# A change to a kernel

A Trainium2 kernel in Tile for eight cores. Each change is traced through the code before it is run; then its result is given, and at the end why.

## The inputs

From the reference program:

~~~python
D_MODEL = 1024
BATCH = 1
SEQ = 512
DEPTH = 1
N_HEADS = 8
HEAD_DIM = 64
ATTN_WIDTH = N_HEADS * HEAD_DIM
MOBA_BLOCK = 256
MOBA_TOPK = 3
Q_CHUNK = 128
POOL_WINDOWS = (2, 4, 8, 16)
N_POOL_GROUPS = len(POOL_WINDOWS)
POOL_WIDTH = D_MODEL // 2
POOL_GROUP_IN = POOL_WIDTH // N_POOL_GROUPS
POOL_GROUP_OUT = D_MODEL // N_POOL_GROUPS
N_BRANCHES = 2
IN_PROJ_WIDTH = 3 * ATTN_WIDTH + POOL_WIDTH + N_BRANCHES * D_MODEL
N_EXPERT_GROUPS = 4
EXPERTS_PER_GROUP = 8
N_EXPERTS = N_EXPERT_GROUPS * EXPERTS_PER_GROUP
TOP_K_INNER = 2
EXPERT_HIDDEN = 256
N_ADA = 6
EPS = 1e-6
kernel_name = "hybrid_moba_pool_hiermoe_adaln"
_drawn_inputs = setup_float32
def setup_float32(seed: int = 0) -> dict:
    key = jax.random.key(0)
    ks = jax.random.split(key, 24)
    f32 = jnp.float32
    L, D = DEPTH, D_MODEL
    def nrm(k, shape, s):
        return jax.random.normal(k, shape, f32) * s
    return {
        "x": nrm(ks[0], (BATCH, SEQ, D), 1.0),
        "c": nrm(ks[1], (BATCH, D), 1.0),
        "w_ada": nrm(ks[2], (L, D, N_ADA * D), 0.5 * D ** -0.5),
        "b_ada": nrm(ks[3], (L, N_ADA * D), 0.01),
        "norm1": 1.0 + nrm(ks[4], (L, D), 0.05),
        "w_in": nrm(ks[5], (L, D, IN_PROJ_WIDTH), D ** -0.5),
        "q_norm": 1.0 + nrm(ks[6], (L, HEAD_DIM), 0.05),
        "k_norm": 1.0 + nrm(ks[7], (L, HEAD_DIM), 0.05),
        "w_attn_up": nrm(ks[8], (L, ATTN_WIDTH, D), ATTN_WIDTH ** -0.5),
        "w_pool": nrm(ks[9], (L, N_POOL_GROUPS, POOL_GROUP_IN, POOL_GROUP_OUT), POOL_GROUP_IN ** -0.5),
        "pool_scale": 1.0 + nrm(ks[10], (L, D), 0.1),
        "w_out": nrm(ks[11], (L, D, D), D ** -0.5),
        "norm2": 1.0 + nrm(ks[12], (L, D), 0.05),
        "w_router_g": nrm(ks[13], (L, D, N_EXPERT_GROUPS), D ** -0.5),
        "b_router_g": nrm(ks[14], (L, N_EXPERT_GROUPS), 0.01),
        "w_router_e": nrm(ks[15], (L, D, N_EXPERTS), D ** -0.5),
        "b_router_e": nrm(ks[16], (L, N_EXPERTS), 0.01),
        "w1": nrm(ks[17], (L, N_EXPERT_GROUPS, EXPERTS_PER_GROUP, D, EXPERT_HIDDEN), D ** -0.5),
        "w3": nrm(ks[18], (L, N_EXPERT_GROUPS, EXPERTS_PER_GROUP, D, EXPERT_HIDDEN), D ** -0.5),
        "w2": nrm(ks[19], (L, N_EXPERT_GROUPS, EXPERTS_PER_GROUP, EXPERT_HIDDEN, D), EXPERT_HIDDEN ** -0.5),
    }
def setup_float32(seed=0):
    import zlib
    import numpy as np
    out = dict(_drawn_inputs(seed))
    spreads = {}
    factors = {'b_ada': 4.5,
     'norm1': 5.324,
     'q_norm': 8.0,
     'k_norm': 8.0,
     'pool_scale': 3.319,
     'norm2': 3.939,
     'b_router_g': 8.0,
     'b_router_e': 8.0}
    for name, (base, spread) in spreads.items():
        noise = np.random.default_rng([zlib.crc32(name.encode()), seed]).standard_normal(out[name].shape)
        drawn = base * np.exp(spread * noise) if base else spread * noise
        out[name] = __import__('jax').numpy.asarray(drawn.astype(out[name].dtype))
    for name, factor in factors.items():
        out[name] = (out[name] * factor).astype(out[name].dtype)
    return out
def setup_inputs():
    return {k: jnp.asarray(v).astype(jnp.bfloat16) for k, v in setup_float32(0).items()}
~~~

## The kernel

This version passes the check below. Parts that the changes do not touch are left out, as marked.

~~~python
import numpy as np
import ml_dtypes
from concourse import mybir
import concourse.bass as bass
F = mybir.dt.float32
BF = mybir.dt.bfloat16
FR = mybir.dt.float32r
H = mybir.dt.float16
ET = mybir.EngineType
U32 = mybir.dt.uint32
ALU = mybir.AluOpType
ACT = mybir.ActivationFunctionType
AX = mybir.AxisListType
ALL = [list(range(8))]
EIGHT = ("core_a", "core_b", "hbm")
EPS = 1e-6
NEG = -1e30
SLOTS = 64
def input_shard_spec():
    grp = ("core_a", "core_b")
    return {
        "w_ada": (None, EIGHT, None),
        "c": (None, EIGHT),
        "w_pool": (None, grp, None, "hbm"),
        "w1": (None, grp, "hbm", None, None),
        "w3": (None, grp, "hbm", None, None),
        "w2": (None, grp, "hbm", None, None),
    }
def _consts():
# ... lines 30 to 55 left out
    return cb.astype(ml_dtypes.bfloat16), cf, tab
def kernel(tc, ins, outs):
    nc = tc.nc
    cbn, cfn, tabn = _consts()
    cb_d = nc.inline_tensor(cbn, name="kc_cb")
    cf_d = nc.inline_tensor(cfn, name="kc_cf")
    tab_d = nc.inline_tensor(tabn, name="kc_tab")
    with tc.sbuf_pool(name="sb", bufs=1) as sb, tc.psum_pool(name="ps", bufs=8) as pp, \
            tc.sbuf_pool(name="mx", bufs=1) as mxp:
        _body(tc, ins, outs, sb, pp, mxp, cb_d, cf_d, tab_d)
def _body(tc, ins, outs, sb, pp, mxp, cb_d, cf_d, tab_d):
    nc = tc.nc
    V, S, G, T, SY = nc.vector, nc.scalar, nc.gpsimd, nc.tensor, nc.sync
    out = outs[0]
    HAND = {ET.PE, ET.Activation, ET.DVE, ET.SP, ET.Pool}
    def st(shape, dt, name, **kw):
        return sb.tile(shape, dt, name=name, **kw)
    def after(a, b):
        tc.add_manual_dep(a.ins, b.ins.name,
                          mybir.DependencyInfo(mybir.DependencyClass.Sync, mybir.DependencyReason.DATA), reason="pace")
    def bank(shape=(128, 512), dt=F, name="bank"):
        return pp.tile(list(shape), dt, name=name, tag="b")
    def bcast(dst, src, pattern, n=None):
        kw = {"repeat": pattern} if " S p" not in pattern.split("->")[0] and "S" not in pattern.split("->")[0] else {"rearrange": pattern}
        with tc.collective(replica_groups=ALL, shared_outs=[dst], sems=1) as cc:
            (recv,) = cc.sems
            inc = cc.remote_dma_broadcast_einops(dst, src, remote_sem=recv, **kw)
            cc.wait_inc(recv, inc, acquire=[dst])
    def warm(n, src, first=None):
        d = bank(name="warm")
        for i in range(n):
            m = T.matmul(d[:], src[:, 0:128], src[:, 0:512], start=True, stop=True)
            if first is not None and i == 0:
                after(m, first)
    ROW = [128, 8, 64]
    kept = {}
    with tc.manual_schedule(engines=HAND):
        pools = _early(**locals())
    _dense(nc, tc, V, S, G, T, SY, st, mxp, bank, bcast, **kept)
    for p in pools:
        p.__exit__(None, None, None)
def _early(tc, ins, outs, sb, pp, mxp, cb_d, cf_d, tab_d, nc, V, S, G, T, SY, out, HAND, st, after, bank, bcast, ROW, warm, kept):
    ea = tc.sbuf_pool(name="ea", bufs=1)
    eap = ea.__enter__()
    e1 = tc.sbuf_pool(name="e1", bufs=1)
    e1p = e1.__enter__()
    def et(shape, dt, name, **kw):
        return eap.tile(shape, dt, name=name, **kw)
    S.preload_act_table_set("natural_log_exp_and_others")
    vecs = et([128, 128], BF, "vecs")
    V.memset(vecs[:], 0.0)
    ccol = st([128, 1], BF, "ccol")
    SY.dma_start(out=ccol[:], in_=ins["c"][0, :].rearrange("(p o) -> p o", o=1))
    wada = e1p.tile([128, 2048], BF, name="wada", offset=0)
    SY.dma_start(out=wada[:, 0:1024], in_=ins["w_ada"][0, :, 0:1024])
    SY.dma_start(out=wada[:, 1024:2048], in_=ins["w_ada"][0, :, 1024:2048])
    cb = st([128, 896], BF, "cb")
    SY.dma_start(out=cb[:, 0:128], in_=cb_d[:, 0:128])
    xt = e1p.tile([128, 4, 1024], BF, name="xt", offset=4096)
    for i in range(4):
        SY.dma_start(out=xt[:, i, :], in_=ins["x"][0, i * 128:(i + 1) * 128, :])
    eva = st([128, 8, 16], F, "eva")
    evb = st([128, 8, 32], F, "evb")
    ada_cc = tc.collective(replica_groups=ALL, shared_outs=[eva[:]], sems=1)
    cc = ada_cc.__enter__()
    G.dma_start(out=vecs[0:48, :], in_=ins["b_ada"][0, :].rearrange("(a b) -> a b", b=128))
    G.dma_start(out=vecs[48:56, :], in_=ins["norm1"][0, :].rearrange("(a b) -> a b", b=128))
    G.dma_start(out=vecs[56:64, :], in_=ins["norm2"][0, :].rearrange("(a b) -> a b", b=128))
    G.dma_start(out=vecs[64:65, 0:64], in_=ins["q_norm"][:, :])
    G.dma_start(out=vecs[64:65, 64:128], in_=ins["k_norm"][:, :])
    G.dma_start(out=cb[:, 128:896], in_=cb_d[:, 128:896])
    ident = cb[:, 0:128]
    maskS = cb[:, 128:256]
    sel24 = cb[0:24, 256:268]
    sel32 = cb[0:32, 288:304]
    onesb = cb[:, 640:768]
    pid = SY.partition_id()
    p2 = pid >> 1
    epsc = st([128, 1], F, "epsc")
    V.memset(epsc[:], EPS)
    onesf = et([128, 128], F, "onesf")
    V.memset(onesf[:], 1.0)
    hb = e1p.tile([128, 128], F, name="hb", offset=24576)
    V.memset(hb[:], 0.0)
    V.memset(hb[0:64, 0:64], 1.0 / 64)
    V.memset(hb[64:128, 64:128], 1.0 / 64)
    onesH = et([128, 128], FR, "onesH")
    ones1 = st([128, 2], FR, "ones1")
    V.tensor_copy(onesH[:], hb[:])
    V.tensor_copy(ones1[:], onesf[:, 0:2])
    p32 = et([128, 528], F, "p32")
    sbt = et([128, 528], F, "sbt")
    V.memset(p32[:, 0:16], 0.0)
    th = st([128, 1], F, "th")
    S.activation(th[:], ccol[:], ACT.Exp, scale=-1.0)
    V.tensor_scalar(th[:], th[:], 1.0, None, op0=ALU.add)
    V.reciprocal(th[:], th[:])
    ca = st([128, 1], F, "ca")
    V.tensor_tensor(ca[:], th[:], ccol[:], op=ALU.mult)
    chl = st([128, 2], BF, "chl")
    V.tensor_copy(chl[:, 0:1], ca[:])
    V.tensor_tensor(chl[:, 1:2], ca[:], chl[:, 0:1], op=ALU.subtract)
    mod = st([128, 48], F, "mod")
    def ada_mm(wada, c0, c1, nm):
        n = c1 - c0
        ps = bank((128, n, 2), F, "adaps")
        for j in range(n):
            T.matmul(ps[:, j, :], wada[:, j * 128:(j + 1) * 128], chl[:], start=True, stop=True)
        return ps
    def ada_sum(ps, nm):
        part = st([128, ps.shape[1]], F, "part" + nm)
        return part, V.tensor_reduce(part[:], ps[:], axis=AX.X, op=ALU.add)
    def ada_recv(every, c0, c1):
        red = V.tensor_reduce(mod[:, c0:c1], every[:].rearrange("p r f -> p f r"), axis=AX.X, op=ALU.add)
        V.tensor_tensor(mod[:, c0:c1], mod[:, c0:c1], badaT[:, c0:c1], op=ALU.add)
        return red
    adaa = ada_mm(wada, 0, 16, "a")
    parta, reda = ada_sum(adaa, "a")
    inc = cc.remote_dma_broadcast_einops(eva[:], parta[:], remote_sem=cc.sems[0], repeat="R p f -> S p R f")
    cc.wait_inc(cc.sems[0], inc, acquire=[eva[:]])
    ada_cc.__exit__(None, None, None)
    win = et([128, 8, 320], BF, "win")
    wi = ins["w_in"]
    def load_win(off, idx, n, o):
        return SY.dma_start(out=win[:, :, o:o + n], in_=wi[0, :, bass.ds(idx * n + off, n)].rearrange("(k p) n -> p k n", p=128))
    after(load_win(0, pid, 64, 0), reda)
    load_win(512, pid, 64, 64)
    load_win(1024, pid, 64, 128)
    load_win(1536, p2, 128, 192)
    tab = st([128, 24], F, "tab")
    SY.dma_start(out=tab[:], in_=tab_d[bass.ds(pid, 1), :].broadcast_to([128, 24]))
    wpl = st([128, 128], BF, "wpl")
    SY.dma_start(out=wpl[:], in_=ins["w_pool"][0, 0, :, :])
    psb = st([128, 1], BF, "psb")
    SY.dma_start(out=psb[:], in_=ins["pool_scale"][0, bass.ds(pid * 128, 128)].rearrange("(p o) -> p o", o=1))
    xo = e1p.tile([64, 1024], BF, name="xo", offset=24576)
    SY.dma_start(out=xo[:], in_=ins["x"][0, bass.ds(pid * 64, 64), :])
    wadb = e1p.tile([128, 4096], BF, name="wadb", offset=16384)
    for i in range(4):
        SY.dma_start(out=wadb[:, i * 1024:1024 + i * 1024], in_=ins["w_ada"][0, :, 2048 + i * 1024:3072 + i * 1024])
    wg = et([128, 8, 256], FR, "wg")
    gpid = G.partition_id()
    def load_gate(q):
        return G.dma_start(out=wg[:, :, q * 128:(q + 1) * 128],
                           in_=wi[0, :, bass.ds(gpid * 128 + 2048 + 1024 * q, 128)].rearrange("(k p) n -> p k n", p=128))
    wup = mxp.tile([128, 8, 1024], BF, name="wup", offset=0)
    upv = ins["w_attn_up"][0, :, :].rearrange("(h d) n -> d h n", d=64)
    for i in range(8):
        SY.dma_start(out=wup[0:64, i, :], in_=upv[:, i, :])
    wr = st([128, 8, 40], BF, "wr")
    br = st([1, 40], BF, "br")
    V.memset(wr[:], 0.0)
    V.memset(br[:], -3e38)
    SY.dma_start(out=wr[:, :, 0:4], in_=ins["w_router_g"][0, :, :].rearrange("(k p) n -> p k n", p=128))
    SY.dma_start(out=wr[:, :, 8:40], in_=ins["w_router_e"][0, :, :].rearrange("(k p) n -> p k n", p=128))
    SY.dma_start(out=br[:, 0:4], in_=ins["b_router_g"][:, :])
    SY.dma_start(out=br[:, 8:40], in_=ins["b_router_e"][:, :])
    wout = mxp.tile([128, 8, 1024], BF, name="wout", offset=16384)
    wov = ins["w_out"][0, :, :].rearrange("(k p) n -> p k n", p=128)
    for i in range(8):
        for h in range(2):
            SY.dma_start(out=wout[:, i, 512 * h:512 * h + 512], in_=wov[:, i, 512 * h:512 * h + 512])
    cf = st([128, 322], F, "cf")
    SY.dma_start(out=cf[:], in_=cf_d[:, :])
    xps = [bank((128, 2, 512), BF, "xp") for _ in range(4)]
    warm(2, wada)
    for i in range(4):
        for k in range(8):
            T.transpose(xps[k // 2][:, k % 2, i * 128:(i + 1) * 128], xt[:, i, k * 128:(k + 1) * 128], ident)
        if i == 2:
            vps = bank((128, 128), BF, "vps")
            T.transpose(vps[:], vecs[:], ident)
    warm(4, xt[:, 0, :])
    ssq = st([128, 4], F, "ssq")
    junk = e1p.tile([128, 1024], BF, name="junk", offset=12288)
    junk2 = e1p.tile([128, 1024], BF, name="junk2", offset=14336)
    S.activation(junk[:], xt[:, 0, :], ACT.Square, accum_out=ssq[:, 0:1])
    S.activation(junk[:], xt[:, 1, :], ACT.Square, accum_out=ssq[:, 1:2])
    V.scalar_tensor_tensor(junk2[:], xt[:, 2, :], 1.0, xt[:, 2, :], op0=ALU.mult, op1=ALU.mult, accum_out=ssq[:, 2:3])
    S.activation(junk[:], xt[:, 3, :], ACT.Square, accum_out=ssq[:, 3:4])
    vt = st([128, 96], F, "vt")
    V.tensor_copy(vt[:], vps[:, 0:96])
    badaT, n1T, n2T = vt[:, 0:48], vt[:, 48:56], vt[:, 56:64]
    gain = st([128, 1], F, "gain")
    V.tensor_scalar(gain[0:64, :], vt[0:64, 64:65], 0.125, None, op0=ALU.mult)
    V.tensor_copy(gain[64:128, :], vt[64:128, 64:65])
    ada_recv(eva, 0, 16)
    A1 = st([128, 8], F, "A1")
    V.scalar_tensor_tensor(A1[:], mod[:, 8:16], 1.0, n1T, op0=ALU.add, op1=ALU.mult)
    hh = et([128, 8, 512], BF, "hh")
    hl = et([128, 8, 512], BF, "hl")
    B1 = st([128, 8, 2], BF, "B1")
    B1g = st([128, 8, 2], FR, "B1g")
    hr = {}
    def widen(eng, k):
        hr[k] = e1p.tile([128, 512], FR, name="hr%d" % k, offset=2048 * ORD.index(k))
        eng.tensor_tensor(hr[k][:], hh[:, k, :], hl[:, k, :], op=ALU.add)
    rc = st([128, 12], F, "rc")
    rc2 = st([128, 2, 12], BF, "rc2")
    lnr = st([128, 4], F, "lnr")
    qk = bank(name="qk")
    pz = bank(name="pz")
    zbp = None
    rcT = et([24, 128], BF, "rcT")
    rsb = et([128, 512], F, "rsb")
    rib = et([128, 512], F, "rib")
    zb = st([128, 4], F, "zb")
    def zcol(ps, o, k, parts):
        for h in parts:
            T.matmul(ps[:], win[:, k, o:o + 128], h[:, k, :], start=(k == 0 and h is hh), stop=(k == 7 and h is hl),
                     skip_group_check=True)
    def zshift(g, o, n):
        for k in range(8):
            T.matmul(zbp[0:n, g, :], win[:, k, o:o + n], B1[:, k, :], start=(k == 0), stop=(k == 7))
        V.tensor_reduce(zb[0:n, g:g + 1], zbp[0:n, g, :], axis=AX.X, op=ALU.add)
    def rows(dst, r0):
        for i in range(4):
            T.matmul(dst[:, i * 128:(i + 1) * 128], sel24[:, r0 + i:r0 + i + 1].to_broadcast([24, 128]), rcT[:], start=True, stop=True)
    vz = bank((128, 4, 64), F, "vz")
    ORD = (0, 2, 4, 6, 1, 3, 5, 7)
    def vcol(k):
        for h in (hh, hl):
            for i in range(4):
                T.matmul(vz[:, i, :], h[:, k, i * 128:(i + 1) * 128], win[:, k, 128:192], start=(k == 0 and i == 0 and h is hh),
                         stop=(k == 7 and h is hl), skip_group_check=True)
    def hi(ps, o, k):
        T.matmul(ps[:], win[:, k, o:o + 128], hh[:, k, :], start=(k == 0), stop=False, skip_group_check=True)
    def lo(ps, o, k):
        T.matmul(ps[:], win[:, k, o:o + 128], hl[:, k, :], start=False, stop=(k == 7), skip_group_check=True)
    for ki, k in enumerate(ORD):
        xk = xps[k // 2][:, k % 2, :]
        S.activation(hh[:, k, :], xk, ACT.Copy, scale=A1[:, k:k + 1])
        if ki in (2, 5):
            xf = e1p.tile([128, 512], F, name="xf%d" % ki, offset={2: 12288, 5: 14336}[ki])
            S.activation(xf[:], xk, ACT.Copy, scale=A1[:, k:k + 1])
            G.tensor_tensor(hl[:, k, :], xf[:], hh[:, k, :], op=ALU.subtract)
            if ki == 2:
                widen(G, ORD[0])
            else:
                load_gate(0)
                load_gate(1)
                widen(G, ORD[1])
                widen(G, ORD[2])
                widen(G, ORD[3])
                widen(G, ORD[4])
        else:
            V.scalar_tensor_tensor(hl[:, k, :], xk, A1[:, k:k + 1], hh[:, k, :], op0=ALU.mult, op1=ALU.subtract)
        hi(qk, 0, k)
        if ki > 0:
            lo(qk, 0, ORD[ki - 1])
        if 2 < ki < 7:
            vcol(ORD[ki - 3])
        if 4 < ki < 7:
            hi(pz, 192, ORD[ki - 5])
        if ki == 6:
            S.copy(rcT[:], rps[:])
        if ki == 3:
            S.activation(lnr[:], ssq[:], ACT.Ln, scale=1.0 / 1024, bias=epsc[:, 0:1])
            S.activation(rc[:, 0:4], lnr[:], ACT.Exp, scale=-0.5)
            S.activation(rc[:, 4:8], lnr[:], ACT.Exp, scale=0.5)
            V.tensor_copy(B1[:, :, 0:1], mod[:, 0:8].unsqueeze(2))
            V.tensor_tensor(B1[:, :, 1:2], mod[:, 0:8].unsqueeze(2), B1[:, :, 0:1], op=ALU.subtract)
            V.tensor_copy(B1g[:, :, 0:1], mod[:, 0:8].unsqueeze(2))
            V.tensor_tensor(B1g[:, :, 1:2], mod[:, 0:8].unsqueeze(2), B1g[:, :, 0:1], op=ALU.subtract)
            V.tensor_scalar(rc[:, 8:12], ssq[:], EPS / 1024, EPS * EPS, op0=ALU.mult, op1=ALU.add)
            V.tensor_copy(rc2[:, 0, :], rc[:])
            V.tensor_tensor(rc2[:, 1, :], rc[:], rc2[:, 0, :], op=ALU.subtract)
        if ki == 5:
            rps = bank((24, 128), BF, "rps")
            T.transpose(rps[:], rc2[:].rearrange("p a b -> p (a b)"), ident)
    zbp = bank((128, 4, 2), F, "zbp")
    for k in range(8):
        T.matmul(zbp[:, 0, :], win[:, k, 0:128], B1[:, k, :], start=(k == 0), stop=(k == 7))
    V.tensor_reduce(zb[:, 0:1], zbp[:, 0, :], axis=AX.X, op=ALU.add)
    rbp = bank(name="rbp")
    rows(rbp, 4)
    S.copy(rib[:], rbp[:])
    vcol(ORD[4])
    vcol(ORD[5])
    lo(qk, 0, 7)
    qf = et([128, 512], F, "qf")
    qsq = et([128, 512], FR, "qsq")
    rq = et([128, 512], F, "rq")
    qkn = et([128, 512], F, "qkn")
# ... lines 340 to 343 left out
    C = [slice(0, 256), slice(256, 512)]
    msq = [bank((128, 256), F, "msq") for _ in range(2)]
    for a in range(2):
        V.scalar_tensor_tensor(qf[:, C[a]], rib[:, C[a]], zb[:, 0:1], qk[:, C[a]], op0=ALU.mult, op1=ALU.add)
        S.activation(qsq[:, C[a]], qf[:, C[a]], ACT.Square)
    widen(V, ORD[6])
    widen(V, ORD[7])
    def msqmm(a):
        for i in range(2):
            T.matmul(msq[a][:, i * 128:(i + 1) * 128], sel24[:, 8 + 2 * a + i:9 + 2 * a + i].to_broadcast([24, 128]), rcT[:],
                     start=(i == 0), stop=False, skip_group_check=True)
        T.matmul(msq[a][:], onesH[:], qsq[:, C[a]], start=False, stop=True, skip_group_check=True)
    def qnorm(a):
        c = C[a]
        S.activation(rq[:, c], msq[a][:], ACT.Ln)
        S.activation(rq[:, c], rq[:, c], ACT.Exp, scale=-0.5)
        V.scalar_tensor_tensor(qkn[:, c], qf[:, c], gain[:, 0:1], rq[:, c], op0=ALU.mult, op1=ALU.mult)
    def qhi(a):
        c = C[a]
        S.copy(K1[64:128, c], qkn[64:128, c])
        S.copy(Lq[0:64, c], qkn[0:64, c])
        return G.tensor_copy(K1[0:64, c], qkn[64:128, c])
    def qlo(a):
        c = C[a]
        V.tensor_tensor(K2[64:128, c], qkn[64:128, c], K1[64:128, c], op=ALU.subtract)
        V.tensor_tensor(Lq[64:128, c], qkn[0:64, c], Lq[0:64, c], op=ALU.subtract)
        V.tensor_copy(K2[0:64, c], K2[64:128, c])
    rbp2 = bank(name="rbp2")
    vcol(ORD[6])
    vcol(ORD[7])
    rows(rbp2, 0)
    S.copy(rsb[:], rbp2[:])
    msqmm(0)
    msqmm(1)
    for k in ORD[2:]:
        hi(pz, 192, k)
    for k in range(8):
        lo(pz, 192, k)
    lag = nc.values_load(tab[0:1, 0:1].bitcast(mybir.dt.int32), engines=(ET.DVE,), min_val=0, max_val=14)
    qnorm(0)
    qnorm(1)
    qhi(0)
    qlo(0)
    kc = qhi(1)
    widen(G, ORD[5])
    for i in range(4):
        S.activation(vx[:, i, :], vz[:, i, :], ACT.Copy, scale=rc[:, i:i + 1])
    S.preload_act_table_set("exp_and_others")
    for i in range(8):
        after(G.tensor_copy(wup[64:128, i, :], wup[0:64, i, :]), kc)
    qlo(1)
    V.tensor_tensor(p32[:, 16:528], pz[:], rsb[:], op=ALU.mult)
    mneg = st([128, 4], F, "mneg")
    den = st([128, 4], F, "den")
    rden = st([128, 4], F, "rden")
    diag = et([128, 4, 128], F, "diag")
    P = et([128, 1280], F, "P")
    POFF = [0, 128, 384, 768]
    pT = [et([128, 384], FR, "pT0"), et([128, 512], FR, "pT1"), et([128, 384], FR, "pT2")]
    PT = {(0, 0): (0, 0), (0, 1): (0, 128), (1, 1): (0, 256), (0, 2): (1, 0), (0, 3): (1, 128), (1, 2): (1, 256), (1, 3): (1, 384),
          (2, 2): (2, 0), (2, 3): (2, 128), (3, 3): (2, 256)}
    at = et([128, 512], BF, "at")
    sps = {}
    def score(i):
        n = 128 * (i + 1)
        ps = sps[i] = bank((128, n), F, "sp")
        T.matmul(ps[:], Lq[:, i * 128:n], K1[:, 0:n], start=True, stop=False)
        T.matmul(ps[:], Lq[:, i * 128:n], K2[:, 0:n], start=False, stop=False)
        T.matmul(ps[:, i * 128:n], ident, maskS, start=False, stop=True)
    def softmax(i):
        n = 128 * (i + 1)
        V.reduce_max(mneg[:, i:i + 1], sps[i][:], axis=AX.X, negate=True)
        S.activation(P[:, POFF[i]:POFF[i] + n], sps[i][:], ACT.Exp, bias=mneg[:, i:i + 1], accum_out=den[:, i:i + 1])
    def recip(i):
        V.reciprocal(rden[:, i:i + 1], den[:, i:i + 1])
        V.tensor_scalar(diag[:, i, :], ident, rden[:, i:i + 1], None, op0=ALU.mult)
    tps = {}
    def turn(i):
        for j in range(i + 1):
            g, c0 = PT[(j, i)]
            if g not in tps:
                tps[g] = bank((128, (384, 512, 384)[g]), F, "tp")
            T.matmul(tps[g][:, c0:c0 + 128], P[:, POFF[i] + 128 * j:POFF[i] + 128 * j + 128], diag[:, i, :], start=True, stop=True)
    avs = {}
    def weigh(a):
        av = avs[a] = bank((64, 256), F, "av")
        n = 2 * a + 2
        for j in range(n):
            lo = max(128 * j, 256 * a)
            g, c0 = PT[(j, lo // 128)]
            w = 256 * a + 256 - lo
            T.matmul(av[:, 256 - w:256], vx[:, j, :], pT[g][:, c0:c0 + w], start=(j == 0), stop=(j == n - 1))
    def attend(a):
        S.activation(at[0:64, C[a]], avs[a][:], ACT.Identity, bias=zb[0:64, 1:2])
        return V.scalar_tensor_tensor(at[64:128, C[a]], avs[a][:], zb[0:64, 1:2], at[0:64, C[a]], op0=ALU.add, op1=ALU.subtract)
    pl = et([128, 512], F, "pl")
    plh = et([128, 512], BF, "plh")
    pll = et([128, 512], BF, "pll")
    def pool_sum():
        V.tensor_tensor_scan(sbt[:, 16:528], p32[:, 16:528], p32[:, bass.ds(lag, 512)], 0.0, op0=ALU.add, op1=ALU.subtract)
    def pool_end():
        V.scalar_tensor_tensor(pl[:, 16:512], sbt[:, 32:528], tab[:, 4:5], p32[:, 32:528], op0=ALU.mult, op1=ALU.subtract)
        V.tensor_tensor(pl[:, 0:16], sbt[:, 16:32], tab[:, 8:24], op=ALU.mult)
        V.tensor_tensor(pl[:, 0:16], pl[:, 0:16], p32[:, 16:32], op=ALU.subtract)
# ... lines 448 to 451 left out
    def gate_lin(q, ps):
        V.tensor_tensor(gpre[:, q, :], ps[:], rsb[:], op=ALU.mult)
    def gate_tanh(q, dst):
        S.activation(dst, gpre[:, q, :], ACT.Tanh, scale=0.5, bias=zbh[:, q:q + 1])
    gaz = bank(name="gaz")
    def gate(q, ps):
        for i, k in enumerate(ORD):
            T.matmul(ps[:], wg[:, k, q * 128:(q + 1) * 128], hr[k][:], start=(i == 0), stop=(i == 7))
# ... lines 460 to 474 left out
    gshs = e1p.tile([2, 256], F, name="gshs", offset=16384)
# ... lines 476 to 498 left out
    V.tensor_tensor(pll[:], pl[:], plh[:], op=ALU.subtract)
    V.tensor_reduce(zb[0:64, 1:2], zbp[0:64, 1, :], axis=AX.X, op=ALU.add)
    V.tensor_scalar(zbh[:], zbp[:, 2:4, 0], 0.5, None, op0=ALU.mult)
    gate_tanh(0, gsend[:, 0, :])
    inc = cc.remote_dma_broadcast_einops(grecv[0][:], gsend[:, 0, :], remote_sem=cc.sems[0], rearrange="R p (S t) -> S p R t")
    gate_lin(1, gpz)
    ada_recv(evb, 16, 48)
    g1 = st([128, 8], F, "g1")
    V.tensor_scalar(g1[:], mod[:, 16:24], 0.5, None, op0=ALU.mult)
    A2 = st([128, 8], F, "A2")
    V.scalar_tensor_tensor(A2[:], mod[:, 32:40], 1.0, n2T, op0=ALU.add, op1=ALU.mult)
    B2s = st([128, 8, 2], BF, "B2s")
    V.tensor_copy(B2s[:, :, 0:1], mod[:, 24:32].unsqueeze(2))
    V.tensor_tensor(B2s[:, :, 1:2], mod[:, 24:32].unsqueeze(2), B2s[:, :, 0:1], op=ALU.subtract)
    m2 = st([128, 2, 2, 8], BF, "m2")
    V.tensor_copy(m2[:, :, 0, :], B2s[:].rearrange("p k q -> p q k"))
    V.tensor_copy(m2[:, 0, 1, :], mod[:, 40:48])
    V.tensor_tensor(m2[:, 1, 1, :], mod[:, 40:48], m2[:, 0, 1, :], op=ALU.subtract)
    weigh(0)
    S.copy(pT[1][:], tps[1][:])
# ... lines 519 to 526 left out
    m2p = bank((32, 128), BF, "m2p")
    T.transpose(m2p[:], m2[:].rearrange("p a b c -> p (a b c)"), ident)
    m2T = st([32, 128], BF, "m2T")
    attend(0)
# ... lines 531 to 533 left out
    S.activation(bpe[:], bp[:], ACT.Copy, scale=psc[:, 0:1])
    V.scalar_tensor_tensor(gsend[:, 1, :], gpre[:, 1, :], 1.0, bpe[:], op0=ALU.add, op1=ALU.mult)
    inca = cc.remote_dma_broadcast_einops(arecv[:], at[:], remote_sem=cc.sems[1], rearrange="R p (S t) -> S p R t")
    incg = cc.remote_dma_broadcast_einops(grecv[1][:], gsend[:, 1, :], remote_sem=cc.sems[2], rearrange="R p (S t) -> S p R t")
# ... lines 538 to 543 left out
    for k in range(8):
        T.transpose(xops[:, k, :], xo[:, k * 128:(k + 1) * 128], ident[0:64, 0:64])
    xoT = st(ROW, F, "xoT")
    S.copy(xoT[:], xops[:])
    brp = bank((128, 40), F, "brp")
    for k in range(8):
        for q in range(2):
            T.matmul(brp[:], B2s[:, k, q:q + 1].to_broadcast([128, 128]), wr[:, k, :], start=(k == 0 and q == 0), stop=False)
    T.matmul(brp[:], onesb[0:1, :], br[:], start=False, stop=True)
    brow = st([128, 40], F, "brow")
    V.tensor_copy(brow[:], brp[:])
    g2r = st([128, 2, 512], F, "g2r")
    warm(2, wout[:, 0, :])
    for hf in range(2):
        gps = bank(name="gps")
# ... lines 559 to 562 left out
    e1.__exit__(None, None, None)
    la = tc.sbuf_pool(name="la", bufs=1, reuse_waits="tile")
    lap = la.__enter__()
    def lt(shape, dt, name, **kw):
        return lap.tile(shape, dt, name=name, **kw)
    w13 = [(lt if e > 1 else st)([128, 2, 8, 256], BF, "w13_%d" % e) for e in range(4)]
    w2 = [(lt if e > 1 else st)([128, 2, 1024], BF, "w2_%d" % e) for e in range(4)]
    def load_expert(e, qs=(0, 1), first=None):
        for q in qs:
            nm = ("w1", "w3")[q]
            for h in range(4):
                ld = SY.dma_start(out=w13[e][:, q, 2 * h:2 * h + 2], in_=ins[nm][0, 0, e, 256 * h:256 * h + 256, :].rearrange("(k p) n -> p k n", p=128))
                if first is not None and h == 0:
                    after(ld, first)
    def load_w2(e, first=None):
        for h in range(4):
            ld = SY.dma_start(out=w2[e][:, h // 2, 512 * (h % 2):512 * (h % 2) + 512], in_=ins["w2"][0, 0, e, 128 * (h // 2):128 * (h // 2) + 128, 512 * (h % 2):512 * (h % 2) + 512])
            if first is not None and h == 0:
                after(ld, first)
    load_expert(0)
    load_w2(0)
# ... lines 584 to 591 left out
def _late(mxp, nc, tc, V, S, G, T, SY, out, st, lt, after, bank, bcast, ROW, ident, onesb, ones1, cb, cf, wup, wout, wr, epsc,
          arecv, grecv, xoT, g1, A2, brow, g2r, B2s, mod, w13, w2, warm, load_expert, load_w2, **_):
    tri2 = cb[:, 384:512]
    islot = cb[:, 512:576]
# ... lines 596 to 613 left out
    PAIR = [slice(2 * m, 2 * m + 2) for m in range(4)]
# ... lines 615 to 617 left out
    def mlo(m):
        c = PAIR[m]
        G.tensor_tensor(ml[:, c], mg[:, c], mh[:, c], op=ALU.subtract)
    def gate2(eng, e, fc):
        w = w2[e][:, fc, :]
        eng.tensor_tensor(w, w, g2r[:].rearrange("p a b -> p (a b)"), op=ALU.mult)
    def gated(m):
        c = PAIR[m]
        V.scalar_tensor_tensor(mg[:, c], grecv[0][:, c], 1.0, bap[m][:], op0=ALU.add, op1=ALU.mult)
    def summed(m):
        c = PAIR[m]
        V.tensor_tensor(mg[:, c], mg[:, c], grecv[1][:, c], op=ALU.add)
        S.copy(mh[:, c], mg[:, c])
    gated(0)
# ... lines 632 to 646 left out
    def proj(n, k):
        for w in (mh, ml):
            T.matmul(mo[n % 4][:, n // 4, :], wout[:, k, n * 128:(n + 1) * 128], w[:, k, :],
                     start=(n < 4 and k == 0 and w is mh), stop=(k == 7 and w is ml), skip_group_check=True)
    for m in range(2):
        for n in range(8):
            for k in (2 * m, 2 * m + 1):
                proj(n, k)
    hc = [mxp.tile([128, 2, 256], BF, name="hc%d" % q, offset=1024 * q) for q in range(4)]
    hs = [mxp.tile([128, 2, 256], BF, name="hs%d" % q, offset=4096 + 1024 * q) for q in range(4)]
# ... lines 657 to 664 left out
    def turned(m):
        for dh in range(2):
            T.transpose(htp[m // 2][dh * 64:dh * 64 + 64, m % 2 * 128:m % 2 * 128 + 128], h2h[:, 4 * dh + m, :], ident)
    def token_rows(c):
        S.activation(ht[c][:], htp[c][:], ACT.Copy, scale=rs2[:, 0:1])
    def logits(m):
        for k in (m, m + 4):
            T.matmul(ms2[:], sq2[:, k].rearrange("p a b -> p (a b)"), onesb[:, 0:2], start=(k == 0), stop=(k == 7))
        for k in (m, m + 4):
            for hf in (0, 64):
                for w in (h2h, h2l):
                    T.matmul(lp[hf:hf + 64, :], w[:, k, :], wr[:, k, :], start=(k == 0 and w is h2h), stop=(k == 7 and w is h2l),
                             skip_group_check=True)
    for m in range(4):
# ... lines 679 to 682 left out
        for n in (m, m + 4):
            V.scalar_tensor_tensor(x2[:, n, :], mo[m][:, n // 4, :], g1[:, n:n + 1], xoT[:, n, :], op0=ALU.mult, op1=ALU.add)
        V.tensor_tensor(xa[:, c], x2[:, c], A2[:, c].unsqueeze(2).to_broadcast([128, 2, 64]), op=ALU.mult)
        S.copy(h2h[:, c], xa[:, c])
# ... lines 687 to 689 left out
        else:
            S.activation(sq2[:, c], xb, ACT.Square)
        if m == 3:
            turned(0)
# ... lines 694 to 701 left out
    tpid = T.partition_id()
    warm(4, xwarm)
    rs2 = st([128, 1], F, "rs2")
    S.activation(rs2[:], ms2[:, 0:1], ACT.Ln, scale=1.0 / 1024, bias=epsc[:, 0:1])
# ... lines 706 to 712 left out
    V.tensor_copy(iotau[:], iota4)
    V.scalar_tensor_tensor(lg[:], lp[:], rs2[:, 0:1], brow[:], op0=ALU.mult, op1=ALU.add)
    gl = lg[:, 0:8]
    g8 = st([128, 8], F, "g8")
    V.max(out=g8[:], in_=gl)
    gi = st([128, 8], U32, "gi")
    V.max_index(out=gi[:], in_max=g8[:], in_values=gl)
# ... lines 720 to 723 left out
    V.scalar_tensor_tensor(el[:], pen[:].unsqueeze(2).to_broadcast([128, 4, 8]), NEG,
                           lg[:, 8:40].rearrange("p (a b) -> p a b", a=4), op0=ALU.mult, op1=ALU.add)
    V.tensor_scalar(gneg[:], g8[:, 0:1], -1.0, None, op0=ALU.mult)
    gex = st([128, 4], F, "gex")
    gsum = st([128, 1], F, "gsum")
    S.activation(gex[:], lg[:, 0:4], ACT.Exp, bias=gneg[:, 0:1], accum_out=gsum[:])
    e8 = st([128, 8], F, "e8")
    elf = el[:].rearrange("p a b -> p (a b)")
    V.max(out=e8[:], in_=elf)
    best = st([128, 8], F, "best")
    V.tensor_reduce(best[:], el[:].rearrange("p a (c e) -> p (a c) e", e=4), axis=AX.X, op=ALU.max)
    pick = st([128, 32], BF, "pick")
    tco = st([128, 8], BF, "tco")
# ... lines 737 to 739 left out
    T.matmul(rko[:], tri2[0:64, :], tco[0:64], start=True, stop=True)
    warm(1, xwarm)
    ex = st([128, 1], F, "ex")
    S.activation(ex[:], e8[:, 0:1], ACT.Exp, scale=-1.0, bias=e8[:, 1:2])
# ... lines 744 to 746 left out
    V.max_index(out=ei[:], in_max=e8[:], in_values=elf)
# ... lines 748 to 755 left out
    cm2 = st([128, 32], F, "cm2")
    V.scalar_tensor_tensor(w12[:, 0:1], ex[:], 1.0, gsum[:], op0=ALU.add, op1=ALU.mult)
    V.reciprocal(w12[:, 0:1], w12[:, 0:1])
    V.tensor_scalar(cm2[:], iota32, eif[:, 1:2], None, op0=ALU.is_equal)
    hp = [bank((128, 2, 256), F, "hp") for _ in range(4)]
    def otm(a, rows):
        return ot[rows, a].rearrange("p r q -> p (r q)")
    def pack(c):
        for a in range(2):
            for dh in range(2):
                rows = slice(dh * 64, dh * 64 + 64)
                T.matmul(hp[2 * c + dh][:, a, :], otm(a, rows), ht[c][rows, :], start=(a == 0), stop=True, skip_group_check=True)
    def of_rows(src, dst):
        wp = bank((128, 2, 32), F, "wcp")
        for a in range(2):
            T.matmul(wp[:, a, :], otm(a, slice(0, 64)), src[0:64, :], start=(a == 0), stop=True, skip_group_check=True)
        return lambda: V.tensor_copy(dst[:], wp[:])
    ic = st([128, 2, 32], BF, "ic")
# ... lines 774 to 776 left out
    pack(1)
    warm(4, xwarm)
    fold()
    def row_send(q):
        (V.tensor_copy if q == 2 else S.copy)(hs[q][:], hp[q][:])
        return cc.remote_dma_broadcast_einops(hc[q][:].rearrange("p a f -> p (a f)"), hs[q][:].rearrange("p a f -> p (a f)"),
                                              remote_sem=cc.sems[q], rearrange="R (S p) f -> S (R p) f")
    def small(dst, src, sem):
        return cc.remote_dma_broadcast_einops(dst[:].rearrange("p a f -> p (a f)"), src[:].rearrange("p a f -> p (a f)"),
                                              remote_sem=cc.sems[sem], rearrange="R (S p) f -> S (R p) f")
    inci = small(ind, ic, 5)
# ... lines 788 to 795 left out
    T.matmul(posp[:, 1, :], onesb[:], ind[:, 0, mine], start=False, stop=True)
    warm(2, xwarm)
    oh = mxp.tile([128, 2, 4, 64], BF, name="oh", offset=28672)
    xg = mxp.tile([128, 8, 256], BF, name="xg", offset=24576)
# ... lines 800 to 803 left out
    V.tensor_tensor(w12[:, 1:2], w12[:, 0:1], ex[:], op=ALU.mult)
    V.scalar_tensor_tensor(cmh[:], cm2[:], w12[:, 1:2], cm[:], op0=ALU.mult, op1=ALU.add)
    b2 = mod[:, 24:32]
    KS = [4 * (q % 2) + 2 * (q // 2) + i for q in range(4) for i in range(2)]
    for n, k in enumerate(KS):
# ... lines 809 to 812 left out
        if n % 2:
            V.tensor_scalar(xg[:, k, :], gb[:], b2[:, k:k + 1], None, op0=ALU.add)
        else:
            S.activation(xg[:, k, :], gb[:], ACT.Identity, bias=b2[:, k:k + 1])
# ... lines 817 to 829 left out
    counts = st([128, 12], F, "counts")
    V.scalar_tensor_tensor(counts[:, 0:4], ind[:, 1, bass.ds(vpid * 4, 4)], 256.0, posp[:, 1, :], op0=ALU.mult, op1=ALU.add)
    V.scalar_tensor_tensor(counts[:, 4:12], tco[:], 64.0, rko[:], op0=ALU.mult, op1=ALU.add)
    V.tensor_scalar(counts[:, 4:12], counts[:, 4:12], 2.0, None, op0=ALU.mult)
    most = st([128, 1], F, "most")
    V.reduce_max(most[:], counts[:], axis=AX.X)
    hid = lt([128, 4, 2, 64], BF, "hid")
    y = lt([128, 2, 2, 512], BF, "y")
    def down(pr):
        for hf in range(2):
            yp = bank(name="yp")
            for q in range(2):
                e = 2 * pr + q
                for fc in range(2):
                    T.matmul(yp[q * 64:q * 64 + 64, :], hid[:, e, fc, :], w2[e][:, fc, hf * 512:(hf + 1) * 512],
                             start=(fc == 0), stop=(fc == 1))
            if pr and hf:
                for c in range(2):
                    S.copy(y[:, pr, hf, c * 256:c * 256 + 256], yp[:, c * 256:c * 256 + 256])
            else:
                (S.copy if hf else V.tensor_copy)(y[:, pr, hf, :], yp[:])
    def up(e):
        ab = bank((128, 2, 2, 64), F, "ab")
        for k in KS:
            for m in range(2):
                for fc in range(2):
                    T.matmul(ab[:, m, fc, :], w13[e][:, m, k, fc * 128:(fc + 1) * 128], xg[:, k, e * 64:e * 64 + 64],
                             start=(k == KS[0] and m == 0 and fc == 0), stop=(k == KS[7]), skip_group_check=True)
        tt = st([128, 2, 64], F, "tt%d" % e)
        S.activation(tt[:], ab[:, 0], ACT.Tanh, scale=0.5)
        V.scalar_tensor_tensor(tt[:], tt[:], 1.0, ab[:, 0], op0=ALU.add, op1=ALU.mult)
        V.tensor_tensor(hid[:, e], tt[:], ab[:, 1], op=ALU.mult)
    up(0)
    up(1)
    etp = bank((128, 2, 64), BF, "etp")
    for a in range(2):
        T.transpose(etp[:, a, :], otm(a, slice(0, 64)), ident[0:64, 0:64])
    et = st([128, 2, 64], BF, "et")
    S.copy(et[:], etp[:])
# ... lines 869 to 888 left out
    part = [mxp.tile([128, 2, 2, 128], BF, name="part%d" % c, offset=16384 + 1024 * c) for c in range(4)]
    precv = [mxp.tile([128, 2, 2, 128], BF, name="precv%d" % c, offset=8192 + 1024 * c) for c in range(4)]
    og = [mxp.tile([128, 8, 256], BF, name="og%d" % c, offset=24576 + 4096 * c) for c in range(2)]
# ... lines 892 to 894 left out
    with tc.collective(replica_groups=ALL, shared_outs=[t[:] for t in precv + og + [mosts]], sems=9) as cc:
# ... lines 896 to 902 left out
        def rows_out(c, pr):
            for a in range(2):
                T.matmul(ops[c][a][:, a], sm[:, pr, a * 128:(a + 1) * 128], y[:, pr, :, c * 128:(c + 1) * 128],
                         start=(pr == 0 and (a == 0 or c in (0, 3))), stop=(pr == 1), skip_group_check=True)
        rows_out(0, 0)
        rows_out(1, 0)
# ... lines 909 to 919 left out
        for c in range(4):
            for w in (x2h, x2l):
                for dh in range(2):
                    T.matmul(fin[c][dh * 64:dh * 64 + 64, :], w[:, dh * 4 + c, :], ident, start=(w is x2h), stop=False, skip_group_check=True)
        for c in range(4):
            cc.wait_inc(sems[c], inc, acquire=[precv[c][:]])
# ... lines 926 to 933 left out
    mostf = st([128, 1], F, "mostf")
    V.reduce_max(mostf[:], mosts[:].rearrange("p r o -> p (r o)"), axis=AX.X)
    mosti = st([128, 1], mybir.dt.int32, "mosti")
    V.tensor_copy(mosti[:], mostf[:])
    for c in range(2):
        SY.dma_start(out=ov[0][:, :, c * 256:(c + 1) * 256], in_=og[c][0:64])
        S.dma_start(out=ov[1][:, :, c * 256:(c + 1) * 256], in_=og[c][64:128])
    return {k: v for k, v in locals().items() if k in ("ht", "ident", "cmh", "x2h", "x2l", "ov", "mosti", "mod", "w13", "w2", "xa", "mg", "mh")}
def _dense(nc, tc, V, S, G, T, SY, st, mxp, bank, bcast, ident, ht, cmh, x2h, x2l, ov, mosti, mod, w13, w2, xa, mg, mh):
    most = nc.values_load(mosti[127:128, 0:1], min_val=0, max_val=512)
    with tc.If(most > SLOTS):
        hg = [mxp.tile([128, 8, 256], BF, name="hg%d" % c, offset=4096 * c) for c in range(2)]
# ... lines 946 to 951 left out
        hT = mxp.tile([128, 8, 512], BF, name="hT", offset=8192)
        for r in range(8):
            for j in range(4):
                tp = bank((128, 128), BF, "dtp")
                T.transpose(tp[:], hg[j // 2][:, r, j % 2 * 128:j % 2 * 128 + 128], ident)
                for dh in range(2):
                    k = dh * 4 + j
                    V.tensor_scalar(hT[:, k, r * 64:(r + 1) * 64], tp[:, dh * 64:dh * 64 + 64], mod[:, 24 + k:25 + k], None, op0=ALU.add)
        hid = mxp.tile([128, 4, 2, 512], BF, name="dhid", offset=24576)
        for e in range(4):
            for fc in range(2):
# ... lines 963 to 967 left out
                S.activation(tt, ab[0][:], ACT.Tanh, scale=0.5)
                V.scalar_tensor_tensor(tt, tt, 1.0, ab[0][:], op0=ALU.add, op1=ALU.mult)
                V.tensor_tensor(hid[:, e, fc, :], tt, ab[1][:], op=ALU.mult)
        part = mxp.tile([128, 8, 512], BF, name="dpart", offset=16384)
        for s in range(8):
            acc = mg[:].rearrange("p a b -> p (a b)")
            for e in range(4):
# ... lines 975 to 981 left out
                else:
                    V.scalar_tensor_tensor(acc, yp[:], cg[:, s, e:e + 1], acc, op0=ALU.mult, op1=ALU.add)
            for dh in range(2):
                rows = slice(dh * 64, dh * 64 + 64)
                V.tensor_scalar(part[rows, s, :], acc[rows], 0.5, None, op0=ALU.mult)
        precv = mxp.tile([128, 8, 512], BF, name="dprecv", offset=8192)
# ... lines 988 to 998 left out
        og = mxp.tile([128, 8, 512], BF, name="dog", offset=24576)
# ... lines 1000 to 1003 left out
~~~

## The check

Each version is built for the chip and then run in the instruction-level simulator with its race detector on. The run must end, and the outputs must be finite and agree with the reference within bounds. A version can fail by a data race, a semaphore race, a deadlock, NaN or inf, wrong values, a read of memory that it has not written, or a refusal by the build. The simulator fills memory that was never written with NaN and refuses most reads of bytes that still belong to an earlier tile. Tile gives a tile its slot at its first write; tiles of one tag take their slots in the order in which the code first writes them, while other ready work may be reordered; a deadlock over slots is found when the kernel is built.

## Change 1, to the kernel above

~~~diff
--- before.py
+++ after.py
@@ -81,12 +81,10 @@
             (recv,) = cc.sems
             inc = cc.remote_dma_broadcast_einops(dst, src, remote_sem=recv, **kw)
             cc.wait_inc(recv, inc, acquire=[dst])
-    def warm(n, src, first=None):
-        d = bank(name="warm")
+    def warm(n, src, d=None):
+        d = d or bank(name="warm")
         for i in range(n):
-            m = T.matmul(d[:], src[:, 0:128], src[:, 0:512], start=True, stop=True)
-            if first is not None and i == 0:
-                after(m, first)
+            T.matmul(d[:], src[:, 0:128], src[:, 0:512], start=True, stop=True)
     ROW = [128, 8, 64]
     kept = {}
     with tc.manual_schedule(engines=HAND):
@@ -102,8 +100,10 @@
     def et(shape, dt, name, **kw):
         return eap.tile(shape, dt, name=name, **kw)
     S.preload_act_table_set("natural_log_exp_and_others")
-    vecs = et([128, 128], BF, "vecs")
-    V.memset(vecs[:], 0.0)
+    zero = e1p.tile([128, 512], BF, name="zero", offset=16384)
+    V.memset(zero[:], 0.0)
+    vecs = et([56, 128], BF, "vecs")
+    vecs2 = et([9, 128], BF, "vecs2")
     ccol = st([128, 1], BF, "ccol")
     SY.dma_start(out=ccol[:], in_=ins["c"][0, :].rearrange("(p o) -> p o", o=1))
     wada = e1p.tile([128, 2048], BF, name="wada", offset=0)
@@ -120,9 +120,9 @@
     cc = ada_cc.__enter__()
     G.dma_start(out=vecs[0:48, :], in_=ins["b_ada"][0, :].rearrange("(a b) -> a b", b=128))
     G.dma_start(out=vecs[48:56, :], in_=ins["norm1"][0, :].rearrange("(a b) -> a b", b=128))
-    G.dma_start(out=vecs[56:64, :], in_=ins["norm2"][0, :].rearrange("(a b) -> a b", b=128))
-    G.dma_start(out=vecs[64:65, 0:64], in_=ins["q_norm"][:, :])
-    G.dma_start(out=vecs[64:65, 64:128], in_=ins["k_norm"][:, :])
+    G.dma_start(out=vecs2[0:8, :], in_=ins["norm2"][0, :].rearrange("(a b) -> a b", b=128))
+    G.dma_start(out=vecs2[8:9, 0:64], in_=ins["q_norm"][:, :])
+    G.dma_start(out=vecs2[8:9, 64:128], in_=ins["k_norm"][:, :])
     G.dma_start(out=cb[:, 128:896], in_=cb_d[:, 128:896])
     ident = cb[:, 0:128]
     maskS = cb[:, 128:256]
@@ -169,6 +169,8 @@
         red = V.tensor_reduce(mod[:, c0:c1], every[:].rearrange("p r f -> p f r"), axis=AX.X, op=ALU.add)
         V.tensor_tensor(mod[:, c0:c1], mod[:, c0:c1], badaT[:, c0:c1], op=ALU.add)
         return red
+    wb = bank(name="warm")
+    warm(8, zero, wb)
     adaa = ada_mm(wada, 0, 16, "a")
     parta, reda = ada_sum(adaa, "a")
     inc = cc.remote_dma_broadcast_einops(eva[:], parta[:], remote_sem=cc.sems[0], repeat="R p f -> S p R f")
@@ -217,31 +219,38 @@
             SY.dma_start(out=wout[:, i, 512 * h:512 * h + 512], in_=wov[:, i, 512 * h:512 * h + 512])
     cf = st([128, 322], F, "cf")
     SY.dma_start(out=cf[:], in_=cf_d[:, :])
+    vps = bank((128, 128), BF, "vps")
+    wb2 = bank(name="warm")
     xps = [bank((128, 2, 512), BF, "xp") for _ in range(4)]
-    warm(2, wada)
+    warm(3, wada, wb2)
     for i in range(4):
         for k in range(8):
             T.transpose(xps[k // 2][:, k % 2, i * 128:(i + 1) * 128], xt[:, i, k * 128:(k + 1) * 128], ident)
+        if i == 1:
+            T.transpose(vps[:, 0:56], vecs[:], ident[0:56, 0:56])
+            warm(1, xt[:, 0, :], wb2)
         if i == 2:
-            vps = bank((128, 128), BF, "vps")
-            T.transpose(vps[:], vecs[:], ident)
-    warm(4, xt[:, 0, :])
+            warm(2, xt[:, 0, :], wb2)
+    warm(2, xt[:, 0, :], wb2)
+    T.transpose(vps[:, 64:73], vecs2[:], ident[0:9, 0:9])
     ssq = st([128, 4], F, "ssq")
     junk = e1p.tile([128, 1024], BF, name="junk", offset=12288)
-    junk2 = e1p.tile([128, 1024], BF, name="junk2", offset=14336)
+    P = et([128, 1280], F, "P")
+    junk2 = P[:, 0:1024]
     S.activation(junk[:], xt[:, 0, :], ACT.Square, accum_out=ssq[:, 0:1])
     S.activation(junk[:], xt[:, 1, :], ACT.Square, accum_out=ssq[:, 1:2])
-    V.scalar_tensor_tensor(junk2[:], xt[:, 2, :], 1.0, xt[:, 2, :], op0=ALU.mult, op1=ALU.mult, accum_out=ssq[:, 2:3])
-    S.activation(junk[:], xt[:, 3, :], ACT.Square, accum_out=ssq[:, 3:4])
-    vt = st([128, 96], F, "vt")
-    V.tensor_copy(vt[:], vps[:, 0:96])
+    S.activation(junk[:], xt[:, 2, :], ACT.Square, accum_out=ssq[:, 2:3])
+    G.tensor_tensor(junk2, xt[:, 3, :], xt[:, 3, :], op=ALU.mult)
+    vt = st([128, 65], F, "vt")
+    V.tensor_copy(vt[:, 0:56], vps[:, 0:56])
     badaT, n1T, n2T = vt[:, 0:48], vt[:, 48:56], vt[:, 56:64]
+    ada_recv(eva, 0, 16)
+    A1 = st([128, 8], F, "A1")
+    V.scalar_tensor_tensor(A1[:], mod[:, 8:16], 1.0, n1T, op0=ALU.add, op1=ALU.mult)
+    V.tensor_copy(vt[:, 56:65], vps[:, 64:73])
     gain = st([128, 1], F, "gain")
     V.tensor_scalar(gain[0:64, :], vt[0:64, 64:65], 0.125, None, op0=ALU.mult)
     V.tensor_copy(gain[64:128, :], vt[64:128, 64:65])
-    ada_recv(eva, 0, 16)
-    A1 = st([128, 8], F, "A1")
-    V.scalar_tensor_tensor(A1[:], mod[:, 8:16], 1.0, n1T, op0=ALU.add, op1=ALU.mult)
     hh = et([128, 8, 512], BF, "hh")
     hl = et([128, 8, 512], BF, "hl")
     B1 = st([128, 8, 2], BF, "B1")
@@ -307,8 +316,10 @@
             vcol(ORD[ki - 3])
         if 4 < ki < 7:
             hi(pz, 192, ORD[ki - 5])
-        if ki == 6:
+        if ki == 7:
             S.copy(rcT[:], rps[:])
+        if ki == 2:
+            V.tensor_reduce(ssq[:, 3:4], junk2, axis=AX.X, op=ALU.add)
         if ki == 3:
             S.activation(lnr[:], ssq[:], ACT.Ln, scale=1.0 / 1024, bias=epsc[:, 0:1])
             S.activation(rc[:, 0:4], lnr[:], ACT.Exp, scale=-0.5)
@@ -397,7 +408,6 @@
     den = st([128, 4], F, "den")
     rden = st([128, 4], F, "rden")
     diag = et([128, 4, 128], F, "diag")
-    P = et([128, 1280], F, "P")
     POFF = [0, 128, 384, 768]
     pT = [et([128, 384], FR, "pT0"), et([128, 512], FR, "pT1"), et([128, 384], FR, "pT2")]
     PT = {(0, 0): (0, 0), (0, 1): (0, 128), (1, 1): (0, 256), (0, 2): (1, 0), (0, 3): (1, 128), (1, 2): (1, 256), (1, 3): (1, 384),
~~~

### Trace

1. Hunks in diff order.
 - `warm`: parameter `first` and its `after` go; an optional PSUM tile `d` comes in.
 - `zero` [128,512] BF at e1p offset 16384. `vecs` shrinks to 56 rows and loses its memset. `vecs2` [9,128] is new.
 - Three GpSimd DMAs now fill `vecs2`.
 - `wb` plus eight matmuls on `zero`.
 - `vps` and `wb2` are created earlier; the warm calls are respread; two transposes go into `vps`.
 - `P` moves up; `junk2` becomes `P[:, 0:1024]`; row block 3's square goes to GpSimd and block 2's to ScalarE.
 - `vt` [128,65] is filled by two copies; `gain` moves after `A1`.
 - `S.copy(rcT...)` moves from ki 6 to ki 7; a new reduce into `ssq[:, 3:4]` comes at ki 2.

2. `warm`. Printed later calls, `warm(2, wout[:, 0, :])` and `warm(4, xwarm)`, use two positional arguments and still bind. No printed call passes `first` to it; the `first=` parameters of `load_expert` and `load_w2` are their own. The dropped `after` ordered only a warming matmul whose result is never read, so no data edge leaves with it.

3. `zero`: 512 × 2 = 1024 bytes, 16384..17408. `V.memset(zero[:], 0.0)` writes it all; `warm(8, zero, wb)` reads `src[:, 0:128]` and `src[:, 0:512]`, both inside. Which tiles share those bytes? `wada` is 0..4096, `xt` 4096..12288, `junk` 12288..14336, `hr` ends at 16384, and `hb` starts at 24576. `wadb` covers 16384..24576 and is written by SY DMAs later in code; `gshs` comes later still. Can `wadb` land under the eight matmuls? Tile tracks the overlap, so its DMAs wait for them, and those matmuls wait only on the memset. No cycle, no unwritten read.

4. `vecs` and `vecs2`. Without the memset, is every byte written? `vecs[0:48]` and `vecs[48:56]` make all 56 rows of 128. `vecs2[0:8]` plus row 8 in halves 0:64 and 64:128 make all nine rows. `T.transpose(vps[:, 0:56], vecs[:], ident[0:56, 0:56])` gives [128,56]; `T.transpose(vps[:, 64:73], vecs2[:], ident[0:9, 0:9])` gives [128,9]. Operands start at partition 0, and `ident` was loaded by the SY DMA of `cb[:, 0:128]`.

5. The nine-column transpose has an odd count. The Trainium skill (PSUM) says a transpose of 2-byte elements writes words of two slots, and that an odd count zeroes the half-word after the last element. Column 64 starts at byte 128, a word boundary; columns 64..71 form four pairs, column 72 is paired with zero, and column 73 is spoiled. Reads are `vps[:, 0:56]` and `vps[:, 64:73]`, so columns 56..63 and 73 onward are never read. The second transpose also clears the bank's bits, but the same page says data stays, so columns 0..55 survive.

6. Index map. `vt[:, 0:56]` = b_ada and norm1; `vt[:, 56:65]` = vps 64..72, so `vt` 56..63 is norm2 and 64 is the q/k norm row. `badaT` 0:48, `n1T` 48:56, `n2T` 56:64, and `gain` reading 64:65 all agree, with width 65 enough. Order on VectorE: copy of 0:56, `ada_recv` (reads `badaT`), `A1` (reads `n1T`), copy of 56:65, `gain`. Each read follows its writer. Does VectorE read `vps` while TensorE writes it? Both transposes precede the first copy in code, and Tile serializes two engines on one bank of a tensor.

7. Slots of tag "b", eight of them, in order of first write. Before: adaps, warm, xps×4, vps, warm = 8, then `qk`. After: wb, adaps, wb2, xps×4, vps (at i = 1) = 8, then `qk`. All eight find a free slot. Calling `bank` for `vps` before `xps` takes nothing, since a slot comes at first write. Ninth, `qk` at ki 0: `wb` is finished after its eight matmuls. Tenth, `vz` at ki 3: `adaps` is finished after its reduce. Eleventh, `pz` at ki 5: `wb2` is finished after the last `warm(2, ...)`. Twelfth, `rps` at ki 5: xps[0] has its last readers (k = 1) at ki 4, and `vps` is also done. Then `zbp` can take xps[1] (done at ki 5), `rbp` xps[2] (ki 6), `rbp2` xps[3] (ki 7), and the first `msq` can take the one of xps[0] and `vps` that `rps` left. The second `msq` can take `qk`, whose readers are the two `qf` instructions, or `rps`; neither depends on `msq`. No slot cycle.

8. `rcT` at ki 7. Its source `rps` is written at ki 5 after `rc2` (ki 3). First readers of `rcT` are `rows(rbp, 4)` after the loop. No TensorE work at ki 6 or 7 needs `rcT`. The later release of `rps` was covered above.

9. `P` and `junk2`. `P` is [128,1280] F, so `P[:, 0:1024]` is 4096 bytes of fp32. `G.tensor_tensor(junk2, xt[:, 3, :], xt[:, 3, :], op=ALU.mult)`: all SBUF, so legal for GpSimd, which may not touch PSUM. Both inputs have 1024 elements, matching the output. `V.tensor_reduce(ssq[:, 3:4], junk2, ...)` reads exactly the 1024 written. It is at ki 2 and `Ln` on `ssq` is at ki 3; the `rc[:, 8:12]` read also follows. Columns 0, 1 and 2 come from ScalarE `accum_out`. All four are written, and the sum is fp32, so the value is as before.

10. Can the new pair deadlock VectorE against GpSimd? The multiply waits only for `xt` and precedes GpSimd's ki 2 subtraction; the reduce waits only for the multiply. `softmax` later writes `P` on ScalarE; Tile holds it behind the reduce. `hr` tiles over `xt` bytes, for example ORD index 2 at 4096..6144, are written after the multiply in code, and the overlap is tracked. Bytes 14336..16384 lost `junk2` and keep `xf5`, then `hr` index 7.

11. Space: `vecs2` adds 256 bytes per partition in `ea`, `vt` drops 96 in `sb`, and `P` is only created earlier. The total cannot be formed; growth is small. Lines 340 to 343, 460 to 474 and 476 to 498 are left out and not judged.

12. Weighing. Every new name has its writer before its first read, slot order keeps the same count before `qk`, and new operands suit their engines. The riskiest new access is the odd nine-column transpose into the shared `vps` bank; `V.tensor_copy(vt[:, 56:65], vps[:, 64:73])` together with the 0:56 copy closes it by avoiding the spoiled half-word. A builder objection to the odd width remains the residual risk. The forecast is a pass.

Verdict before the run: it passes the check (chance of passing: 83 in 100).

### Result

The version passed the check.

## Why change 1 passed

A near version deadlocked:

~~~text
concourse.bass_interp.DeadlockException: Deadlock detected!
Tile junk2_303 (needed by I-307, InstTensorTensor from kernel.py::242) is waiting for a slot of tag 'offset=20480 bytes=4096 bufs=1 align_bytes=32' of pool 'e1' (bufs=1); live tiles on the bytes of that tag's free slots: wadb_209.
If tiles on the same bytes must be live at the same time, give one of them other bytes, for example with offset= or a larger ring window.
Core 0, ins I-342, InstTensorTensor from kernel.py::299 deadlocked waiting for instruction I-307, InstTensorTensor from kernel.py::242 to start in instruction I-342
[cut]
~~~

From that version to this one:

~~~diff
--- before.py
+++ after.py
@@ -236,9 +236,10 @@
     ssq = st([128, 4], F, "ssq")
     junk = e1p.tile([128, 1024], BF, name="junk", offset=12288)
-    junk2 = e1p.tile([128, 1024], F, name="junk2", offset=20480)
+    P = et([128, 1280], F, "P")
+    junk2 = P[:, 0:1024]
     S.activation(junk[:], xt[:, 0, :], ACT.Square, accum_out=ssq[:, 0:1])
     S.activation(junk[:], xt[:, 1, :], ACT.Square, accum_out=ssq[:, 1:2])
     S.activation(junk[:], xt[:, 2, :], ACT.Square, accum_out=ssq[:, 2:3])
-    G.tensor_tensor(junk2[:], xt[:, 3, :], xt[:, 3, :], op=ALU.mult)
+    G.tensor_tensor(junk2, xt[:, 3, :], xt[:, 3, :], op=ALU.mult)
     vt = st([128, 65], F, "vt")
     V.tensor_copy(vt[:, 0:56], vps[:, 0:56])
@@ -319,5 +320,5 @@
             S.copy(rcT[:], rps[:])
         if ki == 2:
-            V.tensor_reduce(ssq[:, 3:4], junk2[:], axis=AX.X, op=ALU.add)
+            V.tensor_reduce(ssq[:, 3:4], junk2, axis=AX.X, op=ALU.add)
         if ki == 3:
             S.activation(lnr[:], ssq[:], ACT.Ln, scale=1.0 / 1024, bias=epsc[:, 0:1])
@@ -408,5 +409,4 @@
     rden = st([128, 4], F, "rden")
     diag = et([128, 4, 128], F, "diag")
-    P = et([128, 1280], F, "P")
     POFF = [0, 128, 384, 768]
     pT = [et([128, 384], FR, "pT0"), et([128, 512], FR, "pT1"), et([128, 384], FR, "pT2")]
~~~

The easiest place to break was where `junk2` gets its bytes. `P = et([128, 1280], F, "P")` with `junk2 = P[:, 0:1024]` puts the squares in pool `ea`, in a tile that nothing earlier in the code uses, so `G.tensor_tensor(junk2, xt[:, 3, :], ...)` waits only for `xt`.

The near version used `offset=20480` in `e1`: 1024 × 4 = 4096 bytes, 20480..24576. `wadb` spans 16384 + 4096 × 2, that is 16384..24576, and its DMAs stand earlier in the code. The message names exactly that: `junk2_303` waits for a slot and the live tile is `wadb_209`. The rule is Tile's, stated in the message: tiles on the same bytes cannot be live at once.

`wadb` stays live until its matmuls, which are in left-out lines, most likely after the `hl` loop. I-342 waits for I-307; I-342 is likely the GpSimd `hl` subtraction queued behind the multiply, and later work needs it before `wadb` can be released. In the kernel before change 1 `junk2` lay at 14336 with 2048 bytes, ending where `wadb` begins. The later `softmax` writes of `P` come after the reduce at `ki == 2`. With no program built, the near version reaches no chip.

The trace in hindsight. Step 10 decided it: "the multiply waits only for `xt`" is true, and it excludes the cycle the near version met. It does not give the ground, which is that `P` lies in `ea`, clear of `wadb`; step 3 had listed `wadb` at 16384..24576 without setting it against `junk2`. Step 12 named the nine-column transpose as riskiest; its reading of the unspoiled columns agrees with the code, yet the near run failed over bytes of `e1`.

Recounted: eight slots before `qk`, 96 bytes off `vt`'s slot, 256 for `vecs2`, byte 128 for column 64. The result settles for the checker the doubt about the odd width and the space sum left open in step 11. Where `wadb` is read rests on left-out lines.

To carry over. When a change gives a scratch tile a fixed offset, or moves it to another pool, compare its byte range with every tile already written and still to be read. If, under `tc.manual_schedule`, the instruction writing it sits on its engine's in-order queue ahead of work which those later reads need, overlapping bytes close a cycle.
